# A change to a kernel

A Trainium2 kernel in Tile for eight cores. Each change is traced through the code before it is run; then its result is given, and at the end why.

## The inputs

From the reference program:

~~~python
D_MODEL = 2048
BATCH = 1
SEQ = 256
DEPTH = 2
CTX_LEN = 256
GRID_W = 64
MIX_WIDTH = D_MODEL
F_GROUPS = 4
F_WIDTH = MIX_WIDTH // 4
F_GDIM = F_WIDTH // F_GROUPS
POOL_WINDOWS = (2, 4, 8, 16)
P_GROUPS = len(POOL_WINDOWS)
P_WIDTH = MIX_WIDTH // 4
P_GDIM = P_WIDTH // P_GROUPS
RET_WIDTH = MIX_WIDTH // 2
RET_HEADS = 8
RET_DK = RET_WIDTH // RET_HEADS
RET_CHUNK = 128
N_BRANCH = 3
ROPE_BASE = 10000.0
EPS = 1e-6
F_X_OFF = 0
F_G_OFF = F_X_OFF + F_WIDTH
P_X_OFF = F_G_OFF + F_WIDTH
P_G_OFF = P_X_OFF + P_WIDTH
R_Q_OFF = P_G_OFF + P_WIDTH
R_K_OFF = R_Q_OFF + RET_WIDTH
R_V_OFF = R_K_OFF + RET_WIDTH
R_G_OFF = R_V_OFF + RET_WIDTH
MG_OFF = R_G_OFF + RET_WIDTH
IN_WIDTH = MG_OFF + N_BRANCH * D_MODEL
kernel_name = "hybrid_fourier_pool_retention_dit"
_drawn_inputs = setup_float32
def setup_float32(seed: int = 0) -> dict:
    key = jax.random.key(0)
    ks = jax.random.split(key, 20)
    f32 = jnp.float32
    D = D_MODEL
    def nrm(k, shape, scale):
        return jax.random.normal(k, shape, f32) * scale
    base_decay = (5.0 + jnp.arange(RET_HEADS, dtype=f32)) * math.log(2.0)
    return {
        "x": nrm(ks[0], (BATCH, SEQ, D), 1.0),
        "c": nrm(ks[1], (BATCH, D), 1.0),
        "ctx": nrm(ks[2], (BATCH, CTX_LEN, D), 1.0),
        "c_ctx": nrm(ks[3], (D,), 1.0),
        "w_ada": nrm(ks[4], (DEPTH, D, 3 * D), D ** -0.5),
        "b_ada": nrm(ks[5], (DEPTH, 3 * D), 0.01),
        "norm_g": 1.0 + nrm(ks[6], (DEPTH, D), 0.02),
        "w_in": nrm(ks[7], (DEPTH, D, IN_WIDTH), D ** -0.5),
        "w_fourier": nrm(ks[8], (DEPTH, F_GROUPS, F_GDIM, F_GDIM), F_GDIM ** -0.5),
        "w_pool": nrm(ks[9], (DEPTH, P_GROUPS, P_GDIM, P_GDIM), P_GDIM ** -0.5),
        "pool_scale": 1.0 + nrm(ks[10], (DEPTH, P_WIDTH), 0.02),
        "ret_decay_logit": base_decay[None, None, :] + nrm(ks[11], (DEPTH, 2, RET_HEADS), 0.1),
        "w_up_fourier": nrm(ks[12], (DEPTH, F_WIDTH, D), F_WIDTH ** -0.5),
        "w_up_pool": nrm(ks[13], (DEPTH, P_WIDTH, D), P_WIDTH ** -0.5),
        "w_up_ret": nrm(ks[14], (DEPTH, RET_WIDTH, D), RET_WIDTH ** -0.5),
        "w_out": nrm(ks[15], (DEPTH, D, D), D ** -0.5),
        "final_norm_g": 1.0 + nrm(ks[16], (D,), 0.02),
    }
def setup_float32(seed=0):
    import zlib
    import numpy as np
    out = dict(_drawn_inputs(seed))
    spreads = {}
    factors = {'b_ada': 3.219, 'norm_g': 2.99, 'pool_scale': 7.593, 'final_norm_g': 2.909}
    for name, (base, spread) in spreads.items():
        noise = np.random.default_rng([zlib.crc32(name.encode()), seed]).standard_normal(out[name].shape)
        drawn = base * np.exp(spread * noise) if base else spread * noise
        out[name] = __import__('jax').numpy.asarray(drawn.astype(out[name].dtype))
    for name, factor in factors.items():
        out[name] = (out[name] * factor).astype(out[name].dtype)
    return out
def setup_inputs():
    return {k: jnp.asarray(v).astype(jnp.bfloat16) for k, v in setup_float32(0).items()}
~~~

## The kernel

This version passes the check below.

~~~python
import math
import ml_dtypes
import numpy as np
from concourse import mybir
import concourse.bass as bass
ALL = ("core_a", "core_b", "hbm")
BF = mybir.dt.bfloat16
F32 = mybir.dt.float32
ACT = mybir.ActivationFunctionType
OP = mybir.AluOpType
AX = mybir.AxisListType
RG = [list(range(8))]
N = 256
D = 2048
EPS = 1e-6
DK = 128
def input_shard_spec():
    return {
        "w_up_fourier": (None, None, ALL),
        "w_up_pool": (None, None, ALL),
        "w_up_ret": (None, None, ALL),
        "w_out": (None, None, ALL),
        "ret_decay_logit": (None, None, ALL),
    }
def _constants():
    bf = ml_dtypes.bfloat16
    t = np.arange(N)
    c = np.arange(128)
    ang_n = 2 * np.pi * np.outer(t, t) / N
    ang_c = 2 * np.pi * np.outer(c, c) / 128
    a_mat = np.zeros((8, 128, 2, 512), np.float64)
    b_mat = np.zeros((8, 128, 3, 128), np.float64)
    flag = np.zeros((8, 128, 2), np.float32)
    for r in range(8):
        if r < 4:
            a0, a1 = np.cos(ang_n) / 16, -np.sin(ang_n) / 16
            b_mat[r, :, 0] = np.cos(ang_c) / math.sqrt(128)
            b_mat[r, :, 1] = np.sin(ang_c) / math.sqrt(128)
            flag[r, :, 0] = 1.0
        else:
            w = (2, 4, 8, 16)[r - 4]
            lo, hi = np.clip(t - w // 2, 0, N), np.clip(t + w // 2, 0, N)
            p = ((t[None, :] >= lo[:, None]) & (t[None, :] < hi[:, None])) / (hi - lo)[:, None] - np.eye(N)
            a0, a1 = p.T, np.zeros((N, N))
            b_mat[r, :, 2] = np.eye(128)
            flag[r, :, 1] = 1.0
        a = np.concatenate([a0, a1], axis=1)
        a_mat[r] = a.reshape(2, 128, 512).transpose(1, 0, 2)
    cols = np.stack([N - 1 - c, N - 1 - 128 - c, c, 128 + c], axis=1)
    inv = 10000.0 ** (-np.arange(32) / 32.0)
    pos = np.stack([t // 64, t % 64])
    d = np.arange(128)
    ang = pos[d // 64] * inv[d % 32][:, None]
    rot = np.zeros((128, 128))
    for x in range(128):
        if (x % 64) < 32:
            rot[x, x + 32] = -1
        else:
            rot[x, x - 32] = 1
    cf = np.concatenate([cols, np.cos(ang), np.sin(ang)], axis=1)
    cb = np.concatenate([rot.T, np.eye(128), np.ones((128, 128))], axis=1)
    return dict(
        a=a_mat.reshape(8 * 128, 1024).astype(bf),
        b=b_mat.reshape(8 * 128, 384).astype(bf),
        flag=flag.reshape(8 * 128, 2),
        cf=np.ascontiguousarray(cf, np.float32),
        cb=np.ascontiguousarray(cb).astype(bf),
    )
def kernel(tc, ins, outs):
    with (
        tc.sbuf_pool(name="cst", bufs=1) as cp,
        tc.sbuf_pool(name="wk", bufs=1) as wk,
        tc.sbuf_pool(name="wts", bufs=1) as wp,
        tc.psum_pool(name="ps", bufs=1) as pp,
        tc.manual_schedule(
            engines={mybir.EngineType.PE, mybir.EngineType.SP, mybir.EngineType.DVE, mybir.EngineType.Activation}
        ),
    ):
        _body(tc, ins, outs, cp, wk, wp, pp)
def _body(tc, ins, outs, cp, wk, wp, pp):
    nc = tc.nc
    V, S, PE, SP, G = nc.vector, nc.scalar, nc.tensor, nc.sync, nc.gpsimd
    K = _constants()
    cten = {n: nc.inline_tensor(a, name="cst" + n) for n, a in K.items()}
    i32 = mybir.dt.int32
    x_in, ctx_in = ins["x"], ins["ctx"]
    wv = [ins["w_in"][l].rearrange("(k p) c -> p k c", p=128) for l in range(2)]
    av = [ins["w_ada"][l].rearrange("(k p) c -> p k c", p=128) for l in range(2)]
    def mmt(shape=(128, 512), dt=F32):
        return pp.tile(list(shape), dt, name="mm", tag="mm", bufs=5)
    def aux(shape, dt=F32):
        return pp.tile(list(shape), dt, name="aux", tag="aux", bufs=3)
    def w256(dt=BF, shape=(128, 16, 256), name="w256"):
        return wp.tile(list(shape), dt, name=name, tag="w256", bufs=8)
    def wkt(shape, dt, name, bufs=1):
        return wk.tile(list(shape), dt, name=name, tag=name, bufs=bufs)
    SYNC = mybir.DependencyInfo(mybir.DependencyClass.Sync, mybir.DependencyReason.DATA)
    chain = []
    def ld2(t, src, col, w):
        for h in range(2):
            ks = slice(h * 8, h * 8 + 8)
            ld(t[:, ks], src[:, ks, bass.ds(col, w)])
    def ld(out, in_, depth=2, after=None):
        i = SP.dma_start(out=out, in_=in_)
        if len(chain) >= depth:
            tc.add_manual_dep(i.ins, chain[-depth].ins.name, SYNC, reason="bounded DMA queue")
        if after is not None:
            tc.add_manual_dep(i.ins, after.ins.name, SYNC, reason="the gather goes first")
        chain.append(i)
        return i
    cb = cp.tile([128, 384], BF, name="cb")
    rot, idb, oneb = cb[:, 0:128], cb[:, 128:256], cb[:, 256:384]
    stage = cp.tile([76, 128], BF, name="stage")
    stage2 = cp.tile([4, 128], BF, name="stage2")
    warm_t = cp.tile([128, 3, 2, 256], BF, name="warm_t", tag="tg0", bufs=1)
    warm_in = warm_t[:, 0].rearrange("p a b -> p (a b)")
    V.memset(warm_in, 0.0)
    raw = cp.tile([64, 2048], BF, name="raw", tag="gm10", bufs=1)
    pid = SP.partition_id()
    pid4 = pid % 4
    fpo = pid * 128 + (pid // 4) * 512
    for v, src in enumerate((ctx_in, x_in)):
        ld(raw[v * 32 : v * 32 + 32, :], src[0, bass.ds(pid * 32, 32), :], 3)
    lgt = cp.tile([128, 4], BF, name="lgt")
    S.dma_start(out=lgt[:], in_=ins["ret_decay_logit"].rearrange("l d h -> (l d h)").partition_broadcast(128))
    cc = cp.tile([128, 4], F32, name="cc")
    cf = cp.tile([128, 512], F32, name="cf")
    ccol, cos, sin = cc[:], cf[:, 0:256], cf[:, 256:512]
    S.dma_start(out=stage[0:16, :], in_=ins["c"][0].rearrange("(k p) -> k p", p=128))
    S.dma_start(out=stage[16:32, :], in_=ins["c_ctx"].rearrange("(k p) -> k p", p=128))
    S.dma_start(out=cb[:], in_=cten["cb"][:, :])
    S.dma_start(out=stage[32:64, :], in_=ins["norm_g"].rearrange("l (k p) -> (l k) p", p=128))
    S.dma_start(out=cc[:], in_=cten["cf"][:, 0:4])
    ada = {}
    def load_ada(l, j, depth=2):
        t = ada[l, j] = w256(name="ada")
        for h in range(2):
            ld(t[:, h * 8 : h * 8 + 8], av[l][:, h * 8 : h * 8 + 8, bass.ds(pid * 256 + j * 2048, 256)], depth)
    load_ada(0, 1, 3)
    bav = ins["b_ada"].rearrange("l (j c) -> (l j) c", j=3)
    for k in range(2):
        SP.dma_start(out=stage[64 + k * 6 : 70 + k * 6, :], in_=bav[:, bass.ds(pid * 256 + k * 128, 128)])
    load_ada(0, 0, 3)
    p1w = [None, None]
    def load_p1(l):
        uvk = wp.tile([128, 16, 384], BF, name="uvk", tag="uvk", bufs=1)
        q, rg, fg = (wp.tile([128, 16, 128], BF, name=n, tag="w128", bufs=4) for n in ("wq", "wrg", "wfg"))
        p1w[l] = uvk, q, rg, fg
        order = [
            (uvk[:, :, 256:384], pid * 128 + 3072),
            (q, pid * 128 + 2048),
            (uvk[:, :, 128:256], pid * 128 + 4096),
            (uvk[:, :, 0:128], fpo),
            (rg, pid * 128 + 5120),
            (fg, fpo + 512),
        ]
        if not l:
            order = order[0:2] + order[4:6] + order[2:4]
        for t, c in order:
            for h in range(2):
                ks = slice(h * 8, h * 8 + 8)
                after = yield
                ld(t[:, ks], wv[l][:, ks, bass.ds(c, 128)], 2, after)
    lp = load_p1(0)
    for _ in range(3):
        next(lp)
    gw, upw, outw = {}, {}, {}
    def load_gate(l, b):
        t = gw[l, b] = w256(name="wgate")
        ld2(t, wv[l], pid * 256 + 6144 + b * 2048, 256)
    def load_up(l):
        t = upw[l] = w256(name="wup")
        ld(t[:, 0:4, :], ins["w_up_fourier"][l].rearrange("(k p) c -> p k c", p=128))
        ld(t[:, 4:8, :], ins["w_up_pool"][l].rearrange("(k p) c -> p k c", p=128))
        ld(t[:, 8:16, :], ins["w_up_ret"][l].rearrange("(k p) c -> p k c", p=128))
    def load_out(l):
        t = outw[l] = w256(name="wout")
        src = ins["w_out"][l].rearrange("(k p) c -> p k c", p=128)
        for h in range(2):
            ld(t[:, h * 8 : h * 8 + 8], src[:, h * 8 : h * 8 + 8])
    def rsqrt(out, in_, n):
        n_p, w = out.shape
        xx = wkt([128, w], F32, f"nx{w}", 2)[0:n_p]
        t = wkt([128, w], F32, f"nt{w}", 2)[0:n_p]
        V.tensor_scalar(xx[:], in_, 1.0 / n, EPS, OP.mult, OP.add)
        V.tensor_scalar(out.bitcast(i32), xx[:].bitcast(i32), 1, None, OP.logical_shift_right)
        V.tensor_scalar(out.bitcast(i32), out.bitcast(i32), -1, 0x5F3759DF, OP.mult, OP.add)
        for _ in range(2):
            V.tensor_tensor(t[:], out, out, OP.mult)
            V.scalar_tensor_tensor(t[:], t[:], -0.5, xx[:], OP.mult, OP.mult)
            V.scalar_tensor_tensor(out, t[:], 1.5, out, OP.add, OP.mult)
    def diag_of(cols):
        dg = wkt([128, 2, 128], F32, "dg", 2)
        for tt in range(2):
            V.tensor_scalar(dg[:, tt], idf[:], cols[:, tt : tt + 1], None, OP.mult)
        return dg
    def row_mm(dg):
        rb = aux([128, 256])
        for tt in range(2):
            PE.matmul(rb[:, tt * 128 : (tt + 1) * 128], lhsT=onef[:], rhs=dg[:, tt], start=True, stop=True)
        return rb
    def row_of(cols):
        return row_mm(diag_of(cols))
    def ag(dst, src, stream, pat="R p f -> S p R f"):
        with tc.collective(replica_groups=RG, shared_outs=[dst], sems=1, stream=stream) as cc:
            (recv,) = cc.sems
            inc = cc.remote_dma_broadcast_einops(dst, src, remote_sem=recv, repeat=pat)
            cc.wait_inc(recv, inc, acquire=[dst])
    idf = cp.tile([128, 128], F32, name="idf")
    onef = cp.tile([128, 128], F32, name="onef")
    V.memset(onef[:], 1.0)
    colp = aux([128, 32], BF)
    PE.transpose(colp[:, 0:32], stage[0:32, :], idb[0:32, 0:32])
    sc = cp.tile([128, 2, 16], BF, name="sc")
    dmask, drow, dcol, bmat, psc, xTo = [], [], [], [], [], []
    scr = cp.tile([128, 4, 512], F32, name="scr", tag="gC", bufs=1)
    scd = cp.tile([128, 2, 2, 256], i32, name="scd", tag="gB", bufs=1)
    G.iota(scd[:, 0], [[-128, 2], [1, 256]], base=0, channel_multiplier=-1)
    G.iota(scd[:, 1, 0], [[1, 256]], base=1, channel_multiplier=0)
    G.iota(scd[:, 1, 1], [[-1, 256]], base=256, channel_multiplier=0)
    dif, crow, du, dw = (scr[:, i] for i in range(4))
    G.tensor_copy(dif, scd[:, 0].rearrange("p a b -> p (a b)"))
    G.tensor_scalar(du, dif, 0.0, None, OP.max)
    G.tensor_scalar(dw, dif, 0.0, None, OP.min)
    G.tensor_copy(crow, scd[:, 1].rearrange("p a b -> p (a b)"))
    lx = cp.tile([128, 4], F32, name="lx")
    l1 = cp.tile([128, 4], F32, name="l1")
    lg = cp.tile([128, 4], F32, name="lg")
    nlg = cp.tile([128, 4], F32, name="nlg")
    lsc = cp.tile([128, 1], F32, name="lsc")
    V.memset(lsc[:], -0.5 * math.log(DK))
    V.tensor_scalar(lx[:], lgt[:], -1.0, None, OP.mult)
    V.tensor_tensor(lx[:], lx[:], lgt[:], OP.min)
    V.tensor_scalar(lg[:], lgt[:], 0.0, None, OP.min)
    hT = cp.tile([128, 2, 256, 16], BF, name="hT")
    sqh = cp.tile([64, 2], F32, name="sqh")
    ssq = cp.tile([64, 1], F32, name="ssq")
    rsx = cp.tile([64, 1], F32, name="rsx")
    junk = hT[:].rearrange("p s n k -> p s (n k)")
    V.tensor_tensor_reduce(junk[0:64, 0, 0:1024], raw[:, 0:1024], raw[:, 0:1024], 1.0, 0.0, OP.mult, OP.add, sqh[:, 0:1])
    S.activation(junk[0:64, 1, 0:1024], raw[:, 1024:2048], ACT.Square, accum_out=sqh[:, 1:2])
    S.activation(sc[:].rearrange("p a b -> p (a b)"), colp[:, 0:32], ACT.Silu)
    S.activation(l1[:], lx[:], ACT.Exp)
    S.activation(l1[:], l1[:], ACT.Ln, bias=onef[:, 0:1])
    V.tensor_tensor(ssq[:], sqh[:, 0:1], sqh[:, 1:2], OP.add)
    rsqrt(rsx[:], ssq[:], D)
    V.tensor_scalar(raw[:], raw[:], rsx[:, 0:1], None, OP.mult)
    tp0 = mmt((128, 16, 64), BF)
    mod = [cp.tile([128, 3, 2, 2], F32, name=f"mod{l}") for l in range(2)]
    modp = cp.tile([128, 2, 2, 2], F32, name="modp")
    col = cp.tile([128, 80], F32, name="col")
    def gemv_mm(l, j):
        ps = aux([128, 2, 2])
        for dt in range(2):
            for k in range(16):
                PE.matmul(
                    ps[:, dt, :],
                    lhsT=ada[l, j][:, k, dt * 128 : (dt + 1) * 128],
                    rhs=sc[:, :, k],
                    start=k == 0,
                    stop=k == 15,
                )
        return ps
    def gemv_out(l, j, ps):
        c0 = 64 + l * 3 + j
        for s in range(2):
            dst = mod[l][:, j, :, s] if l or j == 2 else modp[:, :, j, s]
            w = V.tensor_tensor(dst, ps[:, :, 1 - s], col[:, c0 : c0 + 7 : 6], OP.add)
        return w
    def warm(n):
        ps = mmt((128, 512))
        for _ in range(n):
            PE.matmul(ps[:], lhsT=warm_in[:, 0:128], rhs=warm_in, start=True, stop=True)
    ps1 = gemv_mm(0, 1)
    colp2 = aux([128, 76], BF)
    PE.transpose(colp2[:, :], stage[:, :], idb[0:76, 0:76])
    for k in range(16):
        PE.transpose(tp0[:, k, :], raw[:, k * 128 : (k + 1) * 128], idb[0:64, 0:64])
    ps0 = gemv_mm(0, 0)
    warm(16)
    V.tensor_copy(col[:, 0:76], colp2[:])
    gemv_out(0, 1, ps1)
    modw = gemv_out(0, 0, ps0)
    V.tensor_copy(idf[:], idb)
    modg = cp.tile([128, 8, 8], F32, name="modg")
    ag(modg[:], modp[:].rearrange("p t j v -> p (t j v)"), "a")
    lp.send(modw)
    a0 = cp.tile([128, 16, 2], F32, name="a0")
    mg = modg[:].rearrange("p r (t j v) -> p (r t) j v", t=2, j=2)
    g0 = col[:, 32:48].unsqueeze(2).to_broadcast([128, 16, 2])
    V.scalar_tensor_tensor(a0[:], mg[:, :, 1, :], 1.0, g0, OP.add, OP.mult)
    for v in range(2):
        t = wk.tile([128, 16, 32], F32, name="ht", tag="uv", bufs=1)
        pay = wkt([128, 32, 16], BF, f"m{v + 1}", 2 - v)
        V.tensor_tensor(t[:], tp0[:, :, v * 32 : v * 32 + 32], a0[:, :, v].unsqueeze(2).to_broadcast([128, 16, 32]), OP.mult)
        payw = V.tensor_tensor(pay[:].rearrange("p t k -> p k t"), t[:], mg[:, :, 0, v].unsqueeze(2).to_broadcast([128, 16, 32]), OP.add)
        ag(hT[:, v].rearrange("p (r t) k -> p r (t k)", r=8), pay[:].rearrange("p t k -> p (t k)"), "bc"[v])
    V.tensor_tensor(lg[:], lg[:], l1[:], OP.subtract)
    V.tensor_scalar(nlg[:], lg[:], -1.0, None, OP.mult)
    for l in range(2):
        m = cp.tile([128, 512], F32, name=f"dm{l}")
        V.tensor_scalar(m[:], du, lg[:, 2 * l : 2 * l + 1], None, OP.mult)
        V.scalar_tensor_tensor(m[:], dw, nlg[:, 2 * l + 1 : 2 * l + 2], m[:], OP.mult, OP.add)
        S.activation(m[:], m[:], ACT.Exp, bias=lsc[:, 0:1])
        dmask.append(m)
    for l in range(2):
        r = cp.tile([128, 2, 256], F32, name=f"dr{l}")
        w = cp.tile([128, 4], F32, name=f"dc{l}")
        for d in range(2):
            g1_ = lg[:, 2 * l + d : 2 * l + d + 1]
            S.activation(r[:, d], crow[:, d * 256 : d * 256 + 256], ACT.Exp, scale=g1_, bias=lsc[:, 0:1])
            S.activation(w[:, 2 * d : 2 * d + 2], ccol[:, 2 * d : 2 * d + 2], ACT.Exp, scale=g1_)
        drow.append(r)
        dcol.append(w)
    lp.send(payw)
    SP.dma_start(out=cf[:], in_=cten["cf"][:, 4:516])
    SP.dma_start(out=stage2[0:2, :], in_=ins["pool_scale"][:, bass.ds(pid4 * 128, 128)])
    SP.dma_start(out=stage2[2:4, :], in_=ins["norm_g"][1, bass.ds(pid * 256, 256)].rearrange("(k p) -> k p", p=128))
    for _ in lp:
        pass
    cA = cp.tile([128, 2, 512], BF, name="cA")
    cB = cp.tile([128, 3, 128], BF, name="cB")
    flag = cp.tile([128, 2], F32, name="flag")
    SP.dma_start(out=cA[:].rearrange("p a b -> p (a b)"), in_=cten["a"][bass.ds(pid * 128, 128), :])
    SP.dma_start(out=cB[:].rearrange("p a b -> p (a b)"), in_=cten["b"][bass.ds(pid * 128, 128), :])
    SP.dma_start(out=flag[:], in_=cten["flag"][bass.ds(pid * 128, 128), :])
    wfp = cp.tile([128, 2, 2, 128], BF, name="wfp")
    for l in range(2):
        for n, w in enumerate(("w_fourier", "w_pool")):
            SP.dma_start(out=wfp[:, l, n], in_=ins[w][l, bass.ds(pid4, 1)].rearrange("a p c -> p (a c)"))
    for b in range(3):
        load_gate(0, b)
    load_up(0)
    xown = wkt([128, 2, 2, 256], BF, "x1t")
    for s, src in enumerate((ctx_in, x_in)):
        ld(xown[:, s], src[0, :, bass.ds(pid * 256, 256)].rearrange("(t p) c -> p t c", p=128))
    load_ada(0, 2)
    load_ada(1, 1)
    load_ada(1, 2)
    load_out(0)
    load_ada(1, 0)
    lp = load_p1(1)
    for _ in lp:
        pass
    fgrow = cp.tile([128, 256], BF, name="fgrow")
    SP.dma_start(out=fgrow[:], in_=ins["final_norm_g"][bass.ds(pid * 256, 256)].partition_broadcast(128))
    for b in range(3):
        load_gate(1, b)
    load_up(1)
    load_out(1)
    def channel_matrices():
        c3 = aux([128, 4], BF)
        PE.transpose(c3[:, :], stage2[:, :], idb[0:4, 0:4])
        V.tensor_copy(col[:, 76:80], c3[:])
        for l in range(2):
            ps = aux([128, 2, 128])
            PE.matmul(ps[:, 0], lhsT=cB[:, 0], rhs=wfp[:, l, 0], start=True, stop=False)
            PE.matmul(ps[:, 0], lhsT=cB[:, 2], rhs=wfp[:, l, 1], start=False, stop=True)
            PE.matmul(ps[:, 1], lhsT=cB[:, 1], rhs=wfp[:, l, 0], start=True, stop=True)
            b = cp.tile([128, 2, 128], BF, name=f"bm{l}")
            V.tensor_copy(b[:], ps[:])
            bmat.append(b)
            p = cp.tile([128, 1], F32, name=f"psc{l}")
            V.tensor_scalar(p[:], col[:, 76 + l : 77 + l], flag[:, 1:2], flag[:, 0:1], OP.mult, OP.add)
            psc.append(p)
    def own_residual():
        for s in range(2):
            tp = aux([128, 2, 256], BF)
            for dt in range(2):
                for tt in range(2):
                    PE.transpose(
                        tp[:, dt, tt * 128 : (tt + 1) * 128], xown[:, s, tt, dt * 128 : (dt + 1) * 128], idb
                    )
            t = cp.tile([128, 2, 256], BF, name=f"xTo{s}")
            V.tensor_copy(t[:], tp[:])
            xTo.append(t)
    def colmm(w, h, n):
        ps = mmt((128, n))
        for k in range(16):
            PE.matmul(ps[:], lhsT=w(k), rhs=h(k), start=k == 0, stop=k == 15)
        return ps
    def rope_a(ps):
        kb = wkt([128, 256], BF, "ropeb", 2)
        S.activation(kb[:], ps, ACT.Copy)
        t1 = wkt([128, 256], F32, "rope1", 2)
        V.tensor_tensor(t1[:], ps, cos, OP.mult)
        return kb, t1
    def rope_b(kb, t1, name):
        rp = aux([128, 256])
        PE.matmul(rp[:], lhsT=rot, rhs=kb[:], start=True, stop=True)
        t2 = wkt([128, 256], F32, "rope2", 1)
        V.tensor_tensor(t2[:], rp[:], sin, OP.mult)
        o = wkt([128, 256], BF, name, 1)
        V.tensor_tensor(o[:], t1[:], t2[:], OP.add)
        return o
    def state_mm(l, ktok, vtok):
        kd = wkt([128, 2, 2, 128], BF, "kd", 1)
        for jt in range(2):
            for d in range(2):
                V.tensor_scalar(kd[:, d, jt], ktok(jt), dcol[l][:, 2 * d + jt : 2 * d + jt + 1], None, OP.mult)
        def rest():
            sp = aux([128, 2, 128])
            for d in range(2):
                for jt in range(2):
                    PE.matmul(sp[:, d], lhsT=kd[:, d, jt], rhs=vtok(jt), start=jt == 0, stop=jt == 1)
            st = wkt([128, 2, 128], BF, "state", 1)
            S.activation(st[:], sp[:], ACT.Copy)
            return st
        return rest
    def mixers(l, s, kT, qT, uv, srg, sfg, state, gz, streams):
        z = wkt([128, len(gz), 2, 256 // len(gz)], BF, f"z{s}", 1)
        sp = aux([128, 512])
        for jt in range(2):
            PE.matmul(
                sp[:, jt * 256 : (jt + 1) * 256], lhsT=kT[:, jt * 128 : (jt + 1) * 128], rhs=qT[:], start=True, stop=True
            )
        pm = wkt([128, 512], BF, "pm", 1)
        V.tensor_tensor(pm[:], sp[:], dmask[l][:], OP.mult)
        if state is not None:
            qd = wkt([128, 2, 256], BF, "qd", 1)
            for d in range(2):
                V.tensor_tensor(qd[:, d], qT[:], drow[l][:, d], OP.mult)
        ua = aux([128, 512])
        for tt in range(2):
            PE.matmul(ua[:], lhsT=uv[:, tt, 0:128], rhs=cA[:, tt, :], start=tt == 0, stop=tt == 1)
        uab = wkt([128, 512], BF, "uab", 1)
        S.activation(uab[:], ua[:], ACT.Copy)
        yield
        op = aux([128, 256])
        for jt in range(2):
            PE.matmul(
                op[:],
                lhsT=uv[:, jt, 128:256],
                rhs=pm[:, jt * 256 : (jt + 1) * 256],
                start=jt == 0,
                stop=state is None and jt == 1,
            )
        if state is not None:
            for d in range(2):
                PE.matmul(op[:], lhsT=state[:, d], rhs=qd[:, d], start=False, stop=d == 1)
        sq = wkt([128, 256], BF, "sqo", 1)
        S.activation(sq[:], op[:], ACT.Square)
        zf = aux([128, 256])
        for t in range(2):
            PE.matmul(zf[:], lhsT=bmat[l][:, t], rhs=uab[:, t * 256 : (t + 1) * 256], start=t == 0, stop=t == 1)
        yield
        so = aux([128, 2])
        for tt in range(2):
            PE.matmul(so[:, tt : tt + 1], lhsT=sq[:, tt * 128 : (tt + 1) * 128], rhs=oneb[:, 0:1], start=True, stop=True)
        rr = wkt([128, 2], F32, "rrm", 2)
        rsqrt(rr[:], so[:], DK)
        dg = diag_of(rr)
        halves = lambda ap: ap.rearrange("p (h n) -> p h n", h=len(gz))
        V.scalar_tensor_tensor(z[:, :, 0], halves(zf[:]), psc[l][:, 0:1], halves(sfg), OP.mult, OP.mult)
        osr = wkt([128, 256], F32, "osr", 1)
        V.tensor_tensor(osr[:], op[:], srg, OP.mult)
        yield
        rb = row_mm(dg)
        n = 256 // len(gz)
        for i, g in enumerate(gz):
            V.tensor_tensor(z[:, i, 1], rb[:, i * n : i * n + n], osr[:, i * n : i * n + n], OP.mult)
            ag(g[:], z[:, i].rearrange("p a b -> p (a b)"), streams[i])
    def gates(l, h, tg, order):
        for b, dt in order:
            ps = mmt((128, 256))
            for k in range(16):
                PE.matmul(ps[:], lhsT=gw[l, b][:, k, dt * 128 : (dt + 1) * 128], rhs=h(k), start=k == 0, stop=k == 15)
                if k == 7:
                    yield
            S.activation(tg[:, b, dt, :], ps[:], ACT.Tanh, scale=0.5)
            yield
    def run(gen, n=10**6):
        for _ in range(n):
            if next(gen, StopIteration) is StopIteration:
                return
    def up(l, gz, tg, gm, dts, streams):
        for g, dtg in enumerate(dts):
            m = wkt([128, len(dtg), 256], BF, f"m{len(dtg)}", 3 - len(dtg))
            for i, dt in enumerate(dtg):
                ps = mmt((128, 2, 256))
                pr = mmt((128, 256))
                for dst, k0, k1 in ((ps[:, 0], 0, 4), (ps[:, 1], 4, 8), (pr[:], 8, 16)):
                    for k in range(k0, k1):
                        rhs = gz[:, k, 0:256] if k < 8 else gz[:, k - 8, 256:512]
                        PE.matmul(
                            dst, lhsT=upw[l][:, k, dt * 128 : (dt + 1) * 128], rhs=rhs, start=k == k0, stop=k == k1 - 1
                        )
                t0 = wkt([128, 256], BF, "mt0", 2)
                t1 = wkt([128, 256], BF, "mt1", 2)
                t2 = wkt([128, 256], BF, "mt2", 2)
                V.scalar_tensor_tensor(t0[:], tg[:, 0, dt], 1.0, ps[:, 0], OP.add, OP.mult)
                V.scalar_tensor_tensor(t1[:], tg[:, 1, dt], 1.0, ps[:, 1], OP.add, OP.mult)
                V.tensor_tensor(t0[:], t0[:], t1[:], OP.add)
                V.scalar_tensor_tensor(t2[:], tg[:, 2, dt], 1.0, pr[:], OP.add, OP.mult)
                V.tensor_tensor(m[:, i], t0[:], t2[:], OP.add)
            ag(gm[g][:], m[:].rearrange("p a b -> p (a b)"), streams[g])
            yield
    gh = [cp.tile([128, 2, 2], F32, name=f"gh{l}") for l in range(2)]
    a1 = cp.tile([128, 2, 2], F32, name="a1")
    def out0(s, gm, x1, ssg, stream):
        ps = mmt((128, 2, 256))
        sq = wkt([128, 2, 256], BF, "qd", 1)
        for dt in range(2):
            for j, k in enumerate(list(range(0, 16, 2)) + list(range(1, 16, 2))):
                PE.matmul(
                    ps[:, dt],
                    lhsT=outw[0][:, k, dt * 128 : (dt + 1) * 128],
                    rhs=gm(k),
                    start=j == 0,
                    stop=j == 15,
                )
        for dt in range(2):
            V.scalar_tensor_tensor(x1[:, dt], ps[:, dt], gh[0][:, dt, s : s + 1], xTo[s][:, dt], OP.mult, OP.add)
            S.activation(sq[:, dt], x1[:, dt], ACT.Square)
        yield
        pss = aux([128, 2])
        for tt in range(2):
            for dt in range(2):
                PE.matmul(
                    pss[:, tt : tt + 1],
                    lhsT=sq[:, dt, tt * 128 : (tt + 1) * 128],
                    rhs=oneb[:, 0:1],
                    start=dt == 0,
                    stop=dt == 1,
                )
        ssp = wkt([128, 2], F32, f"ssp{s}", 1)
        V.tensor_copy(ssp[:], pss[:])
        ag(ssg[:], ssp[:], stream)
    def norm1(s, ssg, x1, gx, stream):
        rr = wkt([128, 2], F32, "rrn", 2)
        V.tensor_reduce(rr[:], ssg[:].rearrange("p r t -> p t r"), AX.X, OP.add)
        rq = wkt([128, 2], F32, "rrm", 2)
        rsqrt(rq[:], rr[:], D)
        dg = diag_of(rq)
        yield
        rb = row_mm(dg)
        pay = wkt([128, 2, 256], BF, f"pay{s}", 1)
        t = wkt([128, 2, 256], F32, "hn", 1)
        for dt in range(2):
            V.scalar_tensor_tensor(t[:, dt], x1[:, dt], a1[:, dt, s : s + 1], rb[:], OP.mult, OP.mult)
            V.tensor_scalar(pay[:, dt], t[:, dt], mod[1][:, 0, dt, s : s + 1], None, OP.add)
        ag(gx[:], pay[:].rearrange("p a b -> p (a b)"), stream)
    def gbuf(tag, w=512):
        return cp.tile([128, 8, w], BF, name=tag, tag=tag, bufs=1)
    gz = [gbuf("gB"), gbuf("gA")]
    gmx = gbuf("gC")
    gmc = [gbuf(f"gm1{d}", 256) for d in range(2)]
    x1 = [cp.tile([128, 2, 256], F32, name=f"x1{s}") for s in range(2)]
    tg = [cp.tile([128, 3, 2, 256], BF, name=f"tg{s}") for s in range(2)]
    ssg = [cp.tile([128, 8, 2], F32, name=f"ssg{s}") for s in range(2)]
    uvk, wq, wrg, wfg = p1w[0]
    hs = lambda k, v: hT[:, v, :, k]
    hj = lambda k: hT[:, :, :, k].rearrange("p s n -> p (s n)")
    kps = mmt((128, 512))
    for v in range(2):
        for k in range(16):
            PE.matmul(
                kps[:, v * 256 : v * 256 + 256], lhsT=uvk[:, k, 256:384], rhs=hs(k, v), start=k == 0, stop=k == 15
            )
    kTc = wkt([128, 256], BF, "kT0")
    S.activation(kTc[:], kps[:, 0:256], ACT.Copy)
    rk = rope_a(kps[:, 256:512])
    for l in range(2):
        for jt in range(2):
            dg_ = dmask[l][:, jt * 384 : jt * 384 + 128]
            V.scalar_tensor_tensor(dg_, idf[:], DK**-0.5, dg_, OP.mult, OP.add)
    qps = colmm(lambda k: wq[:, k, :], hj, 512)
    qTc = wkt([128, 256], BF, "qT0")
    S.activation(qTc[:], qps[:, 0:256], ACT.Copy)
    rq_ = rope_a(qps[:, 256:512])
    ps = colmm(lambda k: wrg[:, k, :], hj, 512)
    srg = wkt([128, 512], BF, "srg")
    S.activation(srg[:], ps[:], ACT.Silu)
    kTx = rope_b(*rk, "kT1")
    qTx = rope_b(*rq_, "qT1")
    ps = colmm(lambda k: wfg[:, k, :], hj, 512)
    sfg = wkt([128, 512], BF, "sfg")
    S.activation(sfg[:], ps[:], ACT.Silu)
    channel_matrices()
    ktp = aux([128, 2, 128], BF)
    for jt in range(2):
        PE.transpose(ktp[:, jt], kTc[:, jt * 128 : (jt + 1) * 128], idb)
    uv = wkt([128, 4, 256], BF, "uv")
    def uvmm(t, lhs, w, dst, eng):
        ps = mmt((128, 256))
        for k in range(16):
            PE.matmul(ps[:], lhsT=lhs(k), rhs=w(k), start=k == 0, stop=k == 15)
        if eng:
            V.tensor_copy(dst, ps[:])
        else:
            S.activation(dst, ps[:], ACT.Copy)
    for t in range(4):
        uvmm(
            t,
            lambda k: hT[:, t // 2, (t % 2) * 128 : (t % 2) * 128 + 128, k],
            lambda k: uvk[:, k, 0:256],
            uv[:, t],
            t % 2,
        )
        if t == 1:
            st0 = state_mm(0, lambda jt: ktp[:, jt], lambda jt: uv[:, jt, 128:256])
    state = st0()
    mx = mixers(0, 1, kTx, qTx, uv[:, 2:4], srg[:, 256:512], sfg[:, 256:512], state, [gz[1]], "b")
    mc = mixers(0, 0, kTc, qTc, uv[:, 0:2], srg[:, 0:256], sfg[:, 0:256], None, [gz[0]], "c")
    ORD = [(b, dt) for b in range(3) for dt in range(2)]
    gx_f = gates(0, lambda k: hs(k, 1), tg[1], ORD)
    gc_f = gates(0, lambda k: hs(k, 0), tg[0], ORD)
    next(mx)
    run(gx_f, 1)
    next(mx)
    run(gx_f, 1)
    next(mx)
    run(gx_f, 2)
    run(mx)
    next(mc)
    run(gx_f, 1)
    next(mc)
    run(gx_f, 1)
    next(mc)
    run(gx_f, 2)
    run(mc)
    run(gx_f)
    own_residual()
    run(up(0, gz[1], tg[1], [gmx], [(0, 1)], "d"))
    run(gc_f, 2)
    gemv_out(0, 2, gemv_mm(0, 2))
    V.tensor_scalar(gh[0][:], mod[0][:, 2], 0.5, None, OP.mult)
    run(gc_f, 4)
    gemv_out(1, 1, gemv_mm(1, 1))
    gemv_out(1, 2, gemv_mm(1, 2))
    V.tensor_scalar(gh[1][:], mod[1][:, 2], 0.5, None, OP.mult)
    for dt in range(2):
        V.tensor_scalar(a1[:, dt], mod[1][:, 1, dt], 1.0, col[:, 78 + dt : 79 + dt], OP.add, OP.mult)
    ox = out0(1, lambda k: gmx[:, k // 2, (k % 2) * 256 : (k % 2) * 256 + 256], x1[1], ssg[1], "b")
    next(ox)
    run(gc_f, 1)
    run(ox)
    gemv_out(1, 0, gemv_mm(1, 0))
    run(gc_f, 3)
    gxb = gbuf("gA")
    nx = norm1(1, ssg[1], x1[1], gxb, "a")
    next(nx)
    run(gc_f, 1)
    run(nx)
    run(gc_f)
    run(up(0, gz[0], tg[0], gmc, [(0,), (1,)], "cd"))
    uvk, wq, wrg, wfg = p1w[1]
    hx = lambda k: gxb[:, k // 2, (k % 2) * 256 : (k % 2) * 256 + 256]
    kps = colmm(lambda k: uvk[:, k, 256:384], hx, 256)
    rk = rope_a(kps[:])
    qps = colmm(lambda k: wq[:, k, :], hx, 256)
    rq_ = rope_a(qps[:])
    oc = out0(0, lambda k: gmc[k % 2][:, k // 2, :], x1[0], ssg[0], "b")
    next(oc)
    kTx = rope_b(*rk, "kT1")
    uv = wkt([128, 4, 256], BF, "uv")
    for t in range(2):
        uvmm(t, lambda k: hx(k)[:, t * 128 : (t + 1) * 128], lambda k: uvk[:, k, 0:256], uv[:, t], 0)
        if t == 0:
            run(oc)
            qTx = rope_b(*rq_, "qT1")
    ps = colmm(lambda k: wrg[:, k, :], hx, 256)
    srg = wkt([128, 512], BF, "srg")
    S.activation(srg[:, 0:256], ps[:], ACT.Silu)
    ps = colmm(lambda k: wfg[:, k, :], hx, 256)
    sfg = wkt([128, 512], BF, "sfg")
    S.activation(sfg[:, 0:256], ps[:], ACT.Silu)
    ORD1 = [(b, dt) for dt in range(2) for b in range(3)]
    g1 = gates(1, hx, tg[1], ORD1)
    run(g1, 2)
    gcb = gbuf("gB")
    nx = norm1(0, ssg[0], x1[0], gcb, "c")
    next(nx)
    run(g1, 1)
    run(nx)
    run(g1, 3)
    hc = lambda k: gcb[:, k // 2, (k % 2) * 256 : (k % 2) * 256 + 256]
    for t in range(2):
        uvmm(t, lambda k: hc(k)[:, t * 128 : (t + 1) * 128], lambda k: uvk[:, k, 128:384], uv[:, 2 + t], 0)
    st1 = state_mm(1, lambda jt: uv[:, 2 + jt, 128:256], lambda jt: uv[:, 2 + jt, 0:128])
    run(g1, 1)
    state = st1()
    gzb = [gbuf(f"gm1{d}", 256) for d in range(2)]
    mx = mixers(1, 1, kTx, qTx, uv[:, 0:2], srg[:, 0:256], sfg[:, 0:256], state, gzb, "bc")
    next(mx)
    run(g1, 1)
    next(mx)
    run(g1, 1)
    next(mx)
    run(g1, 2)
    run(mx)
    run(g1)
    scn = cp.tile([128, 2, 8, 256], BF, name="gmb", tag="gC", bufs=1)
    gmb = [scn[:, d] for d in range(2)]
    def up1(tt):
        ts = slice(tt * 128, (tt + 1) * 128)
        m = wkt([128, 2, 128], BF, "m1", 2)
        for dt in range(2):
            ps = mmt((128, 3, 128))
            for b, k0, k1 in ((0, 0, 4), (1, 4, 8), (2, 8, 16)):
                for k in range(k0, k1):
                    PE.matmul(
                        ps[:, b],
                        lhsT=upw[1][:, k, dt * 128 : (dt + 1) * 128],
                        rhs=gzb[tt][:, k % 8, (k // 8) * 128 : (k // 8) * 128 + 128],
                        start=k == k0,
                        stop=k == k1 - 1,
                    )
            t3 = wkt([128, 3, 128], BF, "mt3", 2)
            V.scalar_tensor_tensor(t3[:], tg[1][:, :, dt, ts], 1.0, ps[:], OP.add, OP.mult)
            V.tensor_tensor(t3[:, 0], t3[:, 0], t3[:, 1], OP.add)
            V.tensor_tensor(m[:, dt], t3[:, 0], t3[:, 2], OP.add)
        ag(gmb[tt], m[:].rearrange("p a b -> p (a b)"), "da"[tt])
    def out1(tt):
        pso = mmt((128, 256))
        for k in range(16):
            PE.matmul(
                pso[:],
                lhsT=gmb[tt][:, k // 2, (k % 2) * 128 : (k % 2) * 128 + 128],
                rhs=outw[1][:, k, :],
                start=k == 0,
                stop=k == 15,
            )
        x2 = wkt([128, 256], F32, "rope1", 2)
        V.tensor_tensor(x2[:], pso[:], gr[:], OP.mult)
        V.tensor_tensor(x2[:], x2[:], x1t[:, tt], OP.add)
        pay = wkt([128, 258], BF, "payf", 2)
        junk = wkt([128, 256], BF, "sqo", 1)
        S.activation(junk[:], x2[:], ACT.Square, accum_out=pay[:, 256:258].bitcast(F32))
        V.tensor_tensor(pay[:, 0:256], x2[:], fgrow[:], OP.mult)
        gf = wp.tile([128, 8, 258], BF, name="gf", tag="w256", bufs=8)
        ag(gf[:].bitcast(F32), pay[:].bitcast(F32), "bc"[tt])
        return gf
    def store(tt, gf):
        rr = wkt([128, 1], F32, "rrf", 2)
        rq = wkt([128, 1], F32, "rqf", 2)
        V.tensor_reduce(rr[:], gf[:, :, 256:258].bitcast(F32).rearrange("p r t -> p t r"), AX.X, OP.add)
        rsqrt(rq[:], rr[:], D)
        ob = wp.tile([128, 8, 256], BF, name="ob", tag="w128", bufs=4)
        V.tensor_scalar(ob[:, 0:5], gf[:, 0:5, 0:256], rq[:, 0:1], None, OP.mult)
        S.activation(ob[:, 5:8], gf[:, 5:8, 0:256], ACT.Copy, scale=rq[:, 0:1])
        SP.dma_start(out=outs[0][0, tt * 128 : (tt + 1) * 128, :], in_=ob[:].rearrange("p a b -> p (a b)"))
    up1(0)
    up1(1)
    gr = wkt([128, 256], F32, "grow")
    rb = row_of(gh[1][:, :, 1])
    V.tensor_copy(gr[:], rb[:])
    x1t = wk.tile([128, 2, 256], F32, name="x1t", tag="x1t", bufs=1)
    for tt in range(2):
        tp = aux([128, 256])
        for dt in range(2):
            PE.transpose(tp[:, dt * 128 : (dt + 1) * 128], x1[1][:, dt, tt * 128 : (tt + 1) * 128], idf[:])
        V.tensor_copy(x1t[:, tt], tp[:])
    gf0 = out1(0)
    gf1 = out1(1)
    store(0, gf0)
    store(1, gf1)
~~~

## The check

Each version is built for the chip and then run in the instruction-level simulator with its race detector on. The run must end, and the outputs must be finite and agree with the reference within bounds. A version can fail by a data race, a semaphore race, a deadlock, NaN or inf, wrong values, a read of memory that it has not written, or a refusal by the build. The simulator fills memory that was never written with NaN and refuses most reads of bytes that still belong to an earlier tile. Tile gives a tile its slot at its first write; tiles of one tag take their slots in the order in which the code first writes them, while other ready work may be reordered; a deadlock over slots is found when the kernel is built.

## Change 1, to the kernel above

~~~diff
--- before.py
+++ after.py
@@ -57,7 +57,12 @@
             rot[x, x + 32] = -1
         else:
             rot[x, x - 32] = 1
-    cf = np.concatenate([cols, np.cos(ang), np.sin(ang)], axis=1)
+    def comp(f):
+        t = np.zeros((128, 64))
+        t[:64, :4] = f(ang[:64, ::64])
+        t[64:] = f(ang[64:, :64])
+        return t
+    cf = np.concatenate([cols, comp(np.cos), comp(np.sin)], axis=1)
     cb = np.concatenate([rot.T, np.eye(128), np.ones((128, 128))], axis=1)
     return dict(
         a=a_mat.reshape(8 * 128, 1024).astype(bf),
@@ -142,42 +147,97 @@
         SP.dma_start(out=stage[64 + k * 6 : 70 + k * 6, :], in_=bav[:, bass.ds(pid * 256 + k * 128, 128)])
     load_ada(0, 0, 3)
     p1w = [None, None]
+    gw, upw, outw, own = {}, {}, {}, {}
+    def halves_of(name, t, src, depth=2):
+        for h in range(2):
+            ks = slice(h * 8, h * 8 + 8)
+            after = yield f"{name}.{h}"
+            ld(t[:, ks], src(ks), depth, after)
     def load_p1(l):
         uvk = wp.tile([128, 16, 384], BF, name="uvk", tag="uvk", bufs=1)
         q, rg, fg = (wp.tile([128, 16, 128], BF, name=n, tag="w128", bufs=4) for n in ("wq", "wrg", "wfg"))
         p1w[l] = uvk, q, rg, fg
         order = [
-            (uvk[:, :, 256:384], pid * 128 + 3072),
-            (q, pid * 128 + 2048),
-            (uvk[:, :, 128:256], pid * 128 + 4096),
-            (uvk[:, :, 0:128], fpo),
-            (rg, pid * 128 + 5120),
-            (fg, fpo + 512),
+            ("k", uvk[:, :, 256:384], pid * 128 + 3072),
+            ("q", q, pid * 128 + 2048),
+            ("v", uvk[:, :, 128:256], pid * 128 + 4096),
+            ("u", uvk[:, :, 0:128], fpo),
+            ("rg", rg, pid * 128 + 5120),
+            ("fg", fg, fpo + 512),
         ]
         if not l:
             order = order[0:2] + order[4:6] + order[2:4]
-        for t, c in order:
-            for h in range(2):
-                ks = slice(h * 8, h * 8 + 8)
-                after = yield
-                ld(t[:, ks], wv[l][:, ks, bass.ds(c, 128)], 2, after)
-    lp = load_p1(0)
-    for _ in range(3):
-        next(lp)
-    gw, upw, outw = {}, {}, {}
+        for n, t, c in order:
+            yield from halves_of(f"{n}{l}", t, lambda ks: wv[l][:, ks, bass.ds(c, 128)], 2 if l else 3)
+            if n + str(l) == "q0":
+                small_loads_0()
+    def small_loads_0():
+        SP.dma_start(out=cft[:], in_=cten["cf"][:, 4:132])
+        SP.dma_start(out=stage2[0:2, :], in_=ins["pool_scale"][:, bass.ds(pid4 * 128, 128)])
+        SP.dma_start(
+            out=stage2[2:4, :], in_=ins["norm_g"][1, bass.ds(pid * 256, 256)].rearrange("(k p) -> k p", p=128)
+        )
     def load_gate(l, b):
         t = gw[l, b] = w256(name="wgate")
-        ld2(t, wv[l], pid * 256 + 6144 + b * 2048, 256)
+        yield from halves_of(f"g{l}{b}", t, lambda ks: wv[l][:, ks, bass.ds(pid * 256 + 6144 + b * 2048, 256)])
+    def load_ada_late(l, j):
+        t = ada[l, j] = w256(name="ada")
+        yield from halves_of(f"a{l}{j}", t, lambda ks: av[l][:, ks, bass.ds(pid * 256 + j * 2048, 256)])
     def load_up(l):
         t = upw[l] = w256(name="wup")
-        ld(t[:, 0:4, :], ins["w_up_fourier"][l].rearrange("(k p) c -> p k c", p=128))
-        ld(t[:, 4:8, :], ins["w_up_pool"][l].rearrange("(k p) c -> p k c", p=128))
-        ld(t[:, 8:16, :], ins["w_up_ret"][l].rearrange("(k p) c -> p k c", p=128))
+        for n, k0, k1 in (("fourier", 0, 4), ("pool", 4, 8), ("ret", 8, 16)):
+            after = yield f"up{l}.{n}"
+            ld(t[:, k0:k1, :], ins["w_up_" + n][l].rearrange("(k p) c -> p k c", p=128), 2, after)
     def load_out(l):
         t = outw[l] = w256(name="wout")
         src = ins["w_out"][l].rearrange("(k p) c -> p k c", p=128)
-        for h in range(2):
-            ld(t[:, h * 8 : h * 8 + 8], src[:, h * 8 : h * 8 + 8])
+        yield from halves_of(f"out{l}", t, lambda ks: src[:, ks])
+    def bulk():
+        yield from load_p1(0)
+        SP.dma_start(out=cA[:].rearrange("p a b -> p (a b)"), in_=cten["a"][bass.ds(pid * 128, 128), :])
+        SP.dma_start(out=cB[:].rearrange("p a b -> p (a b)"), in_=cten["b"][bass.ds(pid * 128, 128), :])
+        SP.dma_start(out=flag[:], in_=cten["flag"][bass.ds(pid * 128, 128), :])
+        for l in range(2):
+            for n, w in enumerate(("w_fourier", "w_pool")):
+                SP.dma_start(out=wfp[:, l, n], in_=ins[w][l, bass.ds(pid4, 1)].rearrange("a p c -> p (a c)"))
+        for b in range(3):
+            yield from load_gate(0, b)
+        yield from load_up(0)
+        own["x"] = wkt([128, 2, 2, 256], BF, "x1t")
+        for s, src in enumerate((ctx_in, x_in)):
+            after = yield f"own.{s}"
+            ld(own["x"][:, s], src[0, :, bass.ds(pid * 256, 256)].rearrange("(t p) c -> p t c", p=128), 2, after)
+        yield from load_ada_late(0, 2)
+        yield from load_ada_late(1, 1)
+        yield from load_ada_late(1, 2)
+        yield from load_out(0)
+        yield from load_ada_late(1, 0)
+        yield from load_p1(1)
+        SP.dma_start(out=fgrow[:], in_=ins["final_norm_g"][bass.ds(pid * 256, 256)].partition_broadcast(128))
+        for b in range(3):
+            yield from load_gate(1, b)
+        yield from load_up(1)
+        yield from load_out(1)
+    cft = cp.tile([128, 128], F32, name="cft")
+    cA = cp.tile([128, 2, 512], BF, name="cA")
+    cB = cp.tile([128, 3, 128], BF, name="cB")
+    flag = cp.tile([128, 2], F32, name="flag")
+    wfp = cp.tile([128, 2, 2, 128], BF, name="wfp")
+    fgrow = cp.tile([128, 256], BF, name="fgrow")
+    loads = bulk()
+    pending = [next(loads)]
+    def pull(label, after=None):
+        while True:
+            here = pending[0] == label
+            pending[0] = loads.send(after if here else None) if pending[0] != "out1.1" else finish(after if here else None)
+            if here:
+                return
+    def finish(after):
+        try:
+            loads.send(after)
+        except StopIteration:
+            return None
+    pull("k0.0")
     def rsqrt(out, in_, n):
         n_p, w = out.shape
         xx = wkt([128, w], F32, f"nx{w}", 2)[0:n_p]
@@ -284,7 +344,7 @@
     V.tensor_copy(idf[:], idb)
     modg = cp.tile([128, 8, 8], F32, name="modg")
     ag(modg[:], modp[:].rearrange("p t j v -> p (t j v)"), "a")
-    lp.send(modw)
+    pull("k0.1", modw)
     a0 = cp.tile([128, 16, 2], F32, name="a0")
     mg = modg[:].rearrange("p r (t j v) -> p (r t) j v", t=2, j=2)
     g0 = col[:, 32:48].unsqueeze(2).to_broadcast([128, 16, 2])
@@ -312,42 +372,17 @@
             S.activation(w[:, 2 * d : 2 * d + 2], ccol[:, 2 * d : 2 * d + 2], ACT.Exp, scale=g1_)
         drow.append(r)
         dcol.append(w)
-    lp.send(payw)
-    SP.dma_start(out=cf[:], in_=cten["cf"][:, 4:516])
-    SP.dma_start(out=stage2[0:2, :], in_=ins["pool_scale"][:, bass.ds(pid4 * 128, 128)])
-    SP.dma_start(out=stage2[2:4, :], in_=ins["norm_g"][1, bass.ds(pid * 256, 256)].rearrange("(k p) -> k p", p=128))
-    for _ in lp:
-        pass
-    cA = cp.tile([128, 2, 512], BF, name="cA")
-    cB = cp.tile([128, 3, 128], BF, name="cB")
-    flag = cp.tile([128, 2], F32, name="flag")
-    SP.dma_start(out=cA[:].rearrange("p a b -> p (a b)"), in_=cten["a"][bass.ds(pid * 128, 128), :])
-    SP.dma_start(out=cB[:].rearrange("p a b -> p (a b)"), in_=cten["b"][bass.ds(pid * 128, 128), :])
-    SP.dma_start(out=flag[:], in_=cten["flag"][bass.ds(pid * 128, 128), :])
-    wfp = cp.tile([128, 2, 2, 128], BF, name="wfp")
-    for l in range(2):
-        for n, w in enumerate(("w_fourier", "w_pool")):
-            SP.dma_start(out=wfp[:, l, n], in_=ins[w][l, bass.ds(pid4, 1)].rearrange("a p c -> p (a c)"))
-    for b in range(3):
-        load_gate(0, b)
-    load_up(0)
-    xown = wkt([128, 2, 2, 256], BF, "x1t")
-    for s, src in enumerate((ctx_in, x_in)):
-        ld(xown[:, s], src[0, :, bass.ds(pid * 256, 256)].rearrange("(t p) c -> p t c", p=128))
-    load_ada(0, 2)
-    load_ada(1, 1)
-    load_ada(1, 2)
-    load_out(0)
-    load_ada(1, 0)
-    lp = load_p1(1)
-    for _ in lp:
-        pass
-    fgrow = cp.tile([128, 256], BF, name="fgrow")
-    SP.dma_start(out=fgrow[:], in_=ins["final_norm_g"][bass.ds(pid * 256, 256)].partition_broadcast(128))
-    for b in range(3):
-        load_gate(1, b)
-    load_up(1)
-    load_out(1)
+    pull("q0.0", payw)
+    pull("v1.1")
+    for i in range(2):
+        G.tensor_copy(
+            cf[0:64, i * 256 : i * 256 + 256].rearrange("p (r c) -> p r c", c=64),
+            cft[0:64, 64 * i : 64 * i + 4].unsqueeze(2).to_broadcast([64, 4, 64]),
+        )
+        G.tensor_copy(
+            cf[64:128, i * 256 : i * 256 + 256].rearrange("p (r c) -> p r c", c=64),
+            cft[64:128, 64 * i : 64 * i + 64].unsqueeze(1).to_broadcast([64, 4, 64]),
+        )
     def channel_matrices():
         c3 = aux([128, 4], BF)
         PE.transpose(c3[:, :], stage2[:, :], idb[0:4, 0:4])
@@ -369,7 +404,7 @@
             for dt in range(2):
                 for tt in range(2):
                     PE.transpose(
-                        tp[:, dt, tt * 128 : (tt + 1) * 128], xown[:, s, tt, dt * 128 : (dt + 1) * 128], idb
+                        tp[:, dt, tt * 128 : (tt + 1) * 128], own["x"][:, s, tt, dt * 128 : (dt + 1) * 128], idb
                     )
             t = cp.tile([128, 2, 256], BF, name=f"xTo{s}")
             V.tensor_copy(t[:], tp[:])
@@ -526,7 +561,7 @@
         ssp = wkt([128, 2], F32, f"ssp{s}", 1)
         V.tensor_copy(ssp[:], pss[:])
         ag(ssg[:], ssp[:], stream)
-    def norm1(s, ssg, x1, gx, stream):
+    def norm1(s, ssg, x1, gx, stream, anchor):
         rr = wkt([128, 2], F32, "rrn", 2)
         V.tensor_reduce(rr[:], ssg[:].rearrange("p r t -> p t r"), AX.X, OP.add)
         rq = wkt([128, 2], F32, "rrm", 2)
@@ -537,8 +572,11 @@
         pay = wkt([128, 2, 256], BF, f"pay{s}", 1)
         t = wkt([128, 2, 256], F32, "hn", 1)
         for dt in range(2):
-            V.scalar_tensor_tensor(t[:, dt], x1[:, dt], a1[:, dt, s : s + 1], rb[:], OP.mult, OP.mult)
-            V.tensor_scalar(pay[:, dt], t[:, dt], mod[1][:, 0, dt, s : s + 1], None, OP.add)
+            V.tensor_tensor(t[:, dt], x1[:, dt], rb[:], OP.mult)
+            w = S.activation(
+                pay[:, dt], t[:, dt], ACT.Identity, bias=mod[1][:, 0, dt, s : s + 1], scale=a1[:, dt, s : s + 1]
+            )
+        pull(anchor, w)
         ag(gx[:], pay[:].rearrange("p a b -> p (a b)"), stream)
     def gbuf(tag, w=512):
         return cp.tile([128, 8, w], BF, name=tag, tag=tag, bufs=1)
@@ -576,7 +614,6 @@
     ps = colmm(lambda k: wfg[:, k, :], hj, 512)
     sfg = wkt([128, 512], BF, "sfg")
     S.activation(sfg[:], ps[:], ACT.Silu)
-    channel_matrices()
     ktp = aux([128, 2, 128], BF)
     for jt in range(2):
         PE.transpose(ktp[:, jt], kTc[:, jt * 128 : (jt + 1) * 128], idb)
@@ -599,6 +636,7 @@
         )
         if t == 1:
             st0 = state_mm(0, lambda jt: ktp[:, jt], lambda jt: uv[:, jt, 128:256])
+    channel_matrices()
     state = st0()
     mx = mixers(0, 1, kTx, qTx, uv[:, 2:4], srg[:, 256:512], sfg[:, 256:512], state, [gz[1]], "b")
     mc = mixers(0, 0, kTc, qTc, uv[:, 0:2], srg[:, 0:256], sfg[:, 0:256], None, [gz[0]], "c")
@@ -636,12 +674,12 @@
     run(gc_f, 1)
     run(ox)
     gemv_out(1, 0, gemv_mm(1, 0))
-    run(gc_f, 3)
+    run(gc_f, 2)
     gxb = gbuf("gA")
-    nx = norm1(1, ssg[1], x1[1], gxb, "a")
+    nx = norm1(1, ssg[1], x1[1], gxb, "a", "u1.0")
     next(nx)
-    run(gc_f, 1)
     run(nx)
+    pull("fg1.1")
     run(gc_f)
     run(up(0, gz[0], tg[0], gmc, [(0,), (1,)], "cd"))
     uvk, wq, wrg, wfg = p1w[1]
@@ -662,21 +700,20 @@
     ps = colmm(lambda k: wrg[:, k, :], hx, 256)
     srg = wkt([128, 512], BF, "srg")
     S.activation(srg[:, 0:256], ps[:], ACT.Silu)
+    gcb = gbuf("gB")
+    nx = norm1(0, ssg[0], x1[0], gcb, "c", "out1.0")
+    next(nx)
+    run(nx)
     ps = colmm(lambda k: wfg[:, k, :], hx, 256)
     sfg = wkt([128, 512], BF, "sfg")
     S.activation(sfg[:, 0:256], ps[:], ACT.Silu)
     ORD1 = [(b, dt) for dt in range(2) for b in range(3)]
     g1 = gates(1, hx, tg[1], ORD1)
-    run(g1, 2)
-    gcb = gbuf("gB")
-    nx = norm1(0, ssg[0], x1[0], gcb, "c")
-    next(nx)
-    run(g1, 1)
-    run(nx)
-    run(g1, 3)
+    run(g1, 4)
     hc = lambda k: gcb[:, k // 2, (k % 2) * 256 : (k % 2) * 256 + 256]
     for t in range(2):
         uvmm(t, lambda k: hc(k)[:, t * 128 : (t + 1) * 128], lambda k: uvk[:, k, 128:384], uv[:, 2 + t], 0)
+    pull("out1.1")
     st1 = state_mm(1, lambda jt: uv[:, 2 + jt, 128:256], lambda jt: uv[:, 2 + jt, 0:128])
     run(g1, 1)
     state = st1()
~~~

### Trace

1. Hunks in order.
 - `_constants`: `cf` shrinks to 4+64+64 = 132 columns.
 - Loads become the generator `bulk()`, stepped by `pull(label, after)`. Tags `w256` (8), `w128` (4), `uvk` (1) and `x1t` are touched, and new tile `cft` is 512 B.
 - `pull("k0.1", modw)` and `pull("q0.0", payw)` replace the sends.
 - Four `G.tensor_copy` fill `cf`.
 - `own["x"]` replaces `xown`.
 - `norm1` writes `pay` by `S.activation` and pulls an anchor.
 - `channel_matrices()` moves below the `uvmm` loop.
 - The gate step counts change, and `norm1(0)` moves before the layer-1 `wfg` matmul.

2. Is the compressed table the same table? `ang = pos[d // 64] * inv`. For d<64, pos is t//64, so `ang[:64, ::64]` is (64,4), one value per r. For d≥64 it is t%64, so `ang[64:, :64]` is (64,64). With t = r*64+c, the lower copy broadcasts column r over c and the upper copy broadcasts column c over r. For i=0 the reads are `cft[0:64, 0:4]` and `cft[64:128, 0:64]`; for i=1 they are 64:68 and 64:128. The writes cover cf columns 0:256 and 256:512 on all 128 partitions. `cos` and `sin` are therefore complete.

3. Who writes `cft`? `small_loads_0` runs after the `ld` of q0.1, from `cten["cf"][:, 4:132]`, 128 columns. Both copies follow `pull("v1.1")` in code, so the write precedes the read and the tile dependency orders them. Pool reads and writes SBUF only, fp32 to fp32, starting at partitions 0 and 64. Each Q7 core copies within its own partitions, so the skill's warning about consecutive Pool instructions on different cores does not bite. `rope_a` on V reads `cf` later in code, with a tracked dependency. `cc` still reads columns 0:4.

4. Names inside the generators: `cft`, `cA`, `cB`, `flag`, `wfp`, `fgrow` are created before `loads = bulk()` is advanced. Does a lambda see a later `c`? It is called in the same loop trip before `c` changes, since `yield from` finishes first. It closes.

5. `pull` by hand. `pending = ["k0.0"]`. `pull("k0.0")`: here is true, send(None) issues k0.0, pending k0.1. `pull("k0.1", modw)` issues it with the dependency; pending q0.0. `pull("q0.0", payw)` matches; pending q0.1. `pull("v1.1")` walks q0.1, the small loads, rg0, fg0, v0, u0, constants, gates 0, up0, own, a02, a11, a12, out0, a10, k1, q1, v1; pending u1.0. `norm1(1)` pulls "u1.0" with its activation. `pull("fg1.1")` ends at g10.0 after the `fgrow` DMA. `norm1(0)` pulls to "out1.0". The last pull finds pending "out1.1", takes `finish`, StopIteration is caught and it returns. No label is skipped, and no loop runs past the end.

6. Is any weight read in code before its load? `gemv_mm(1, 0)` needs a10, pulled early. Layer 1 k and q come from the v1.1 pull; u, rg, fg arrive by fg1.1, before `p1w[1]` is used. `gates(1,...)` looks up `gw[1,b]` lazily, first at `run(g1, 4)`, after `norm1(0)` pulled g10 to up1. `upw[1]` and `outw[1]` are complete at out1.1, before `up1`. Every read follows its writer.

7. Can the new anchors deadlock with slots? `w256` order: a01, a00, g00, g01, g02, up0, a02, a11 fill eight. a12 and out0 take the slots of a01 and a00, already spent. a10 needs another freed slot, at the latest g00 after both streams' b=0 gates, or a02 after its GEMV; the latter needs only earlier SP loads. k1 needs uvk0, read by the `uvmm` loop. u1.0 waits on the pay of `norm1(1)`, whose inputs are `mod[1]` (a10, already issued), `ssg[1]` and `x1[1]` (out0, already issued). No input lies behind u1.0 on SP.

8. out1.0 waits on `norm1(0)`. Before it on SP stand g10, g11, g12, up1. Their slots come from layer-0 gates, up0, out0 and ada tiles, whose last readers are up to `oc`, before `norm1(0)` in code and needing no later load. `norm1(0)` needs ssg[0] from `oc`, whose `gmc` comes from `up(0, gz[0])`. `w128`: wq0, wrg0, wfg0, wq1, then rg1 and fg1 take layer-0 slots. No cycle.

9. k0.1 waits on `modw`: it needs a01, a00, stage and b_ada loads, all issued earlier on SP or S. `payw` needs the first gather, then V work. Neither needs k0.1 or q0.0. Could a Pool copy placed before the "b"/"c" gathers block them? It waits on cft, which waits on `payw`, not on those gathers.

10. `norm1` operands. `V.tensor_tensor(t, x1, rb)` has one PSUM input. The activation computes scale*in+bias with [128,1] fp32 operands, matching the old (x1·a1·rb)+mod, and writes bf16 SBUF. The skill's ScalarE page allows per-partition scale and bias, and identity is among its cheap functions. `w` is an instruction handle like `modw`.

11. Gate counts. `gc_f` has 12 yields: 2+4+1+2 = 9, so (2,0) stands half done while `row_mm` writes an aux tile; `mm` and `aux` tiles are different live PSUM tiles, so its `start=True` cannot clear the open group's bits. `run(gc_f)` finishes. `g1`: 4, then 5, 6, 7, 9, then the remainder. All tanh results exist before `up1`.

12. Moved `channel_matrices`: bm and psc are first read in `mixers`, later. In aux (3 banks), ktp is consumed by V in `state_mm` at t==1, freeing it without any later PE work; c3 and two ps are evacuated by V. It closes.

13. Remote reuse of gB by the earlier `norm1(0)` gather: a peer sends only after all ssg[0] parts arrive, and this core's part follows its own reads of gz[0] in `up` through `gmc` and `oc`. Stream order per letter is unchanged: "c" after `up`'s "c", before mixers.

14. Space: growth is 512 B, and all large tags together stay well below the limit, so no sum is needed.

15. The riskiest new access is the Pool-built `cf` read by `rope_a`; the two slice sets in step 2 cover it and the tile dependency orders it. The next risk, u1.0 and out1.0 anchored to `norm1`, closes in steps 7 and 8. The forecast is that the version passes.

Verdict before the run: it passes the check (chance of passing: 88 in 100).

### Result

The version passed the check.

## Why change 1 passed

A near version read memory that it had not written, or went out of bounds:

~~~text
concourse.bass_interp.WorkerFailure: Worker process crashed during simulation: 1 (exit code 1), 3 (exit code 1), 4 (exit code 1), 5 (exit code 1), 6 (exit code 1), 7 (exit code 1), 8 (exit code 1)
Worker 1 raised RuntimeError: Attempt to read data for sbuf tensor uvk_404 (id: 68) accessed memory that's potentially conflicting with
- uvk_141 (line 157, id: 22)
(The other workers' errors are in this exception's `raised`, and on stderr.)
~~~

From that version to this one:

~~~diff
--- before.py
+++ after.py
@@ -680,4 +680,5 @@
     next(nx)
     run(nx)
+    pull("fg1.1")
     run(gc_f)
     run(up(0, gz[0], tg[0], gmc, [(0,), (1,)], "cd"))
~~~

The place most likely to break is the layer-1 `uvk`. It has one slot (`tag="uvk", bufs=1`), and the new tile takes it at its first write, the k1 load reached by `pull("v1.1")`. The u part, `uvk[:, :, 0:128]`, is written only by the labels u1.0 and u1.1. `norm1(1)` pulls only "u1.0", which leaves `pending` at u1.1.

`pull("fg1.1")`, right after `run(nx)`, issues u1.1 and both halves of rg1 and fg1. Only then does the code trace `uvmm` with `lambda k: uvk[:, k, 0:256]` and the matmuls on `wrg` and `wfg`.

The near version lacks that one line, and its next pull is "out1.0", inside `norm1(0)`. That comes after the layer-1 `uvmm` loop and the `wrg` matmul in code. So `uvk[:, 8:16, 0:128]` is read before any write under the new name, and those bytes still belong to the old tile. The message says so: a read of `uvk_404` conflicting with `uvk_141`. The message does not name the reader, but the layer-1 `uvmm` loop over `uvk[:, k, 0:256]` is the only code that reads those columns of the new tile. The rule comes from the checker: it refuses most reads of bytes that still belong to an earlier tile, and it refused this one.

On a chip. No chip run of this version is shown, and a pass in the simulator leaves that open.

The trace in hindsight. The forecast was right. Steps 5 and 6 decided it: step 5 places `pull("fg1.1")` before layer 1, and step 6 ties u, rg and fg to it before use.

Step 11 holds on a recount. A block yields twice, so 2+4+1+2 = 9 of the 12 steps finish four blocks and stop at `k == 7` of the fifth, (2,0), which is half done until `run(gc_f)`.

Step 3's reason, that each Q7 core copies within its own partitions, is not what makes the copies safe. The four copies read only `cft`, which a DMA wrote, and write separate parts of `cf`, so no Pool instruction there reads or rewrites what another one wrote.

Step 14 is false at "well below the limit, so no sum is needed". Counted from the printed tiles, the tags of 512 B or more alone take about 205 KiB per partition, and the Trainium skill's SBUF page gives about 208 KiB usable. The 512 B of `cft` fit, but with little room.

Step 8's slot matching named groups rather than each tile. The pass settles both points for the build and the simulator.

To carry over. When loads become a generator advanced by labels, list for each read of a tile the label that writes those bytes, and check that a pull reaching that label stands earlier in the code, above all where a one-slot tag is reused.
